# A change to a kernel

A Trainium2 kernel in Tile. Each change is traced through the code before it is run; then its result is given, and at the end why.

## The inputs

From the reference program:

~~~python
D_MODEL = 1024
BATCH = 1
SEQ = 256
DEPTH = 2
D_CONV = D_MODEL
CONV_WIDTH = 3
RET_HEADS = 4
RET_QK_DIM = 128
RET_V_DIM = 256
RET_QK = RET_HEADS * RET_QK_DIM
RET_V = RET_HEADS * RET_V_DIM
CHUNK = 128
ROPE_BASE = 10000.0
D_FF = 4 * D_MODEL
EPS = 1e-6
MAX_START = 1024
IN_SIZES = (D_CONV, D_CONV, D_CONV, RET_QK, RET_QK, RET_V, RET_V, D_MODEL, D_MODEL)
D_IN = 3 * D_CONV + 2 * RET_QK + 2 * RET_V + 2 * D_MODEL
kernel_name = "hybrid_conv_retention_gated_block"
_drawn_inputs = setup_inputs
def setup_inputs(seed: int = 0) -> dict:
    key = jax.random.key(seed)
    ks = jax.random.split(key, 14)
    f32 = jnp.float32
    def dense(k, fan_in, fan_out):
        return jax.random.normal(k, (DEPTH, fan_in, fan_out), f32) * (fan_in ** -0.5)
    def gain(k, shape):
        return 1.0 + 0.02 * jax.random.normal(k, shape, f32)
    x = jax.random.normal(ks[0], (BATCH, SEQ, D_MODEL), f32)
    start = jax.random.randint(ks[1], (BATCH, 1), 0, MAX_START, dtype=jnp.int32)
    positions = (start + jnp.arange(SEQ, dtype=jnp.int32)[None, :]).astype(jnp.int32)
    return {
        "x": x,
        "positions": positions,
        "norm_mix": gain(ks[2], (DEPTH, D_MODEL)),
        "w_in": dense(ks[3], D_MODEL, D_IN),
        "conv_w": jax.random.normal(ks[4], (DEPTH, CONV_WIDTH, D_CONV), f32) * (CONV_WIDTH ** -0.5),
        "w_conv_out": dense(ks[5], D_CONV, D_MODEL),
        "ret_norm": gain(ks[6], (DEPTH, RET_V)),
        "w_ret_out": dense(ks[7], RET_V, D_MODEL),
        "w_o": dense(ks[8], D_MODEL, D_MODEL),
        "norm_mlp": gain(ks[9], (DEPTH, D_MODEL)),
        "w_up": dense(ks[10], D_MODEL, D_FF),
        "w_down": dense(ks[11], D_FF, D_MODEL),
        "norm_final": gain(ks[12], (D_MODEL,)),
    }
def setup_inputs(seed=0):
    import zlib
    import numpy as np
    out = dict(_drawn_inputs(seed))
    spreads = {}
    factors = {'ret_norm': 6.841, 'norm_final': 8.36, 'norm_mlp': 3.237}
    for name, (base, spread) in spreads.items():
        noise = np.random.default_rng([zlib.crc32(name.encode()), seed]).standard_normal(out[name].shape)
        drawn = base * np.exp(spread * noise) if base else spread * noise
        out[name] = __import__('jax').numpy.asarray(drawn.astype(out[name].dtype))
    for name, factor in factors.items():
        out[name] = (out[name] * factor).astype(out[name].dtype)
    return out
~~~

## The kernel

This version passes the check below.

~~~python
import math
from contextlib import ExitStack
import numpy as np
import concourse.bass as bass
import concourse.tile as tile
from concourse import mybir
from concourse._compat import with_exitstack
from concourse.masks import make_identity
F32 = mybir.dt.float32
F32R = mybir.dt.float32r
BF16 = mybir.dt.bfloat16
I32 = mybir.dt.int32
AF = mybir.ActivationFunctionType
ALU = mybir.AluOpType
P = 128
D = 1024
T = 256
KT = D // P
DEPTH = 2
HEADS = 4
DFF = 4096
EPS = 1e-6
NPAIR = 4
BLK = KT * 2 * P
FIRST = (1, 1, 2, 4)
WARM = 8
Q0, K0, V0, G0, GA0, GB0 = 3072, 3584, 4096, 5120, 6144, 7168
IN_ORDER = (
    [("q", Q0), ("q", Q0 + 256), ("k", K0), ("k", K0 + 256)]
    + [("v", V0 + 256 * i) for i in range(4)]
    + [("g", G0 + 256 * i) for i in range(4)]
    + [(n, o + 256 * i) for i in range(4) for n, o in (("cc", 1024), ("cu", 2048), ("cb", 0))]
    + [("ga", GA0 + 256 * i) for i in range(4)]
    + [("gb", GB0 + 256 * i) for i in range(4)]
)
BLOCKS_PER_LAYER = 32 + 4 * 3 + 16 + 16
G_MIX, G_MLP, G_RET, W_CONV, PER_LAYER = 0, 8, 16, 24, 48
@with_exitstack
def trunk_kernel(ctx, tc, xT, pos, w, par, cst, mask, out):
    nc = tc.nc
    PS = bass.MemoryType.PSUM
    const = ctx.enter_context(tc.tile_pool(name="const", bufs=1))
    raw_p = ctx.enter_context(tc.tile_pool(name="raw", bufs=3))
    hi_p = ctx.enter_context(tc.tile_pool(name="whi", bufs=3))
    lo_p = ctx.enter_context(tc.tile_pool(name="wlo", bufs=3))
    s8 = ctx.enter_context(tc.tile_pool(name="s8", bufs=11))
    tmp = ctx.enter_context(tc.tile_pool(name="tmp", bufs=8))
    small = ctx.enter_context(tc.tile_pool(name="small", bufs=4))
    sums = ctx.enter_context(tc.tile_pool(name="sums", bufs=1))
    bc = ctx.enter_context(tc.tile_pool(name="bc", bufs=1))
    ps_main = ctx.enter_context(tc.tile_pool(name="ps_main", bufs=5, space=PS))
    ps_misc = ctx.enter_context(tc.tile_pool(name="ps_misc", bufs=3, space=PS))
    n_par = par.shape[1]
    x = const.tile([P, KT, T], F32, name="x")
    ident = const.tile([P, P], F32, name="ident")
    ones = const.tile([P, P], F32, name="ones")
    idle = const.tile([P, 2 * T], BF16, name="idle")
    par_sb = const.tile([P, n_par], F32, name="par_sb")
    cst_sb = const.tile([P, 2], F32, name="cst_sb")
    mask_sb = const.tile([P, HEADS, T], F32, name="mask_sb")
    cos_t = const.tile([P, T], F32, name="cos_t")
    sin_t = const.tile([P, T], F32, name="sin_t")
    def stile(name, dt=F32):
        return s8.tile([P, KT, T], dt, tag="s8", name=name)
    def t2(name, dt=F32):
        return tmp.tile([P, 2, T], dt, tag="tmp", name=name)
    def split_block(raw, hi, lo, s):
        nc.scalar.copy(hi[:, s], raw[:, s])
        nc.vector.tensor_tensor(out=lo[:, s], in0=raw[:, s], in1=hi[:, s].bitcast(F32), op=ALU.subtract)
    def block_tiles():
        raw = raw_p.tile([P, BLK], F32, tag="raw", name="raw")
        whi = hi_p.tile([P, BLK], F32R, tag="whi", name="whi")
        wlo = lo_p.tile([P, BLK], F32R, tag="wlo", name="wlo")
        return raw, whi, wlo
    def load_block(i):
        raw, whi, wlo = block_tiles()
        nc.sync.dma_start(out=raw, in_=w[i])
        for p in range(2):
            split_block(raw, whi, wlo, slice(p * BLK // 2, (p + 1) * BLK // 2))
        return whi, wlo
    cnt = [0]
    ready = []
    def next_block(width=2 * P):
        i = cnt[0]
        cnt[0] += 1
        parts = ready.pop() if ready else load_block(i)
        return tuple(t.rearrange("p (k n) -> p k n", n=width) for t in parts)
    waiting = []
    def later(n, fn, *args):
        waiting.append([cnt[0] + n, fn, args])
    def run_waiting(everything=False):
        while True:
            due = [e for e in waiting if everything or e[0] <= cnt[0]]
            if not due:
                return
            waiting.remove(due[0])
            due[0][1](*due[0][2])
    def three(o, a, b, s, e, skip=True):
        (ah, al), (bh, bl) = a, b
        nc.tensor.matmul(o, lhsT=ah, rhs=bh, start=s, stop=False, skip_group_check=skip)
        nc.tensor.matmul(o, lhsT=ah, rhs=bl, start=False, stop=False, skip_group_check=skip)
        nc.tensor.matmul(o, lhsT=al, rhs=bh, start=False, stop=e, skip_group_check=skip)
    def proj(act, n_blocks=1):
        ps = ps_main.tile([P, 2, T], F32, tag="mm", name="ps")
        for b in range(n_blocks):
            whi, wlo = next_block()
            ahi, alo = act[b]
            for k in range(KT):
                for j in range(2):
                    c = slice(j * P, (j + 1) * P)
                    three(
                        ps[:, j, :], (whi[:, k, c], wlo[:, k, c]), (ahi[:, k, :], alo[:, k, :]),
                        b == 0 and k == 0 and j == 0, b == n_blocks - 1 and k == KT - 1,
                    )
            run_waiting()
        return ps
    def proj_one(act, n_blocks=2):
        ps = ps_main.tile([P, T], F32, tag="mm", name="ps1")
        n = 2 * KT
        for b in range(n_blocks):
            whi, wlo = next_block(P)
            for k in range(n):
                ahi, alo = act[(b * n + k) // KT]
                three(
                    ps, (whi[:, k, :], wlo[:, k, :]), (ahi[:, k % KT, :], alo[:, k % KT, :]),
                    b == 0 and k == 0, b == n_blocks - 1 and k == n - 1,
                )
            run_waiting()
        return ps
    def proj_tokens(act):
        ps = ps_main.tile([P, 2, T], F32, tag="mm", name="ps")
        whi, wlo = next_block()
        ahi, alo = act
        for k in range(KT):
            for j in range(2):
                c = slice(j * P, (j + 1) * P)
                (o, s, e) = (ps[:, j, :], k == 0 and j == 0, k == KT - 1)
                nc.tensor.matmul(o, lhsT=ahi[:, k, c], rhs=whi[:, k, :], start=s, stop=False, skip_group_check=True)
                nc.tensor.matmul(o, lhsT=ahi[:, k, c], rhs=wlo[:, k, :], start=False, stop=False, skip_group_check=True)
                nc.tensor.matmul(o, lhsT=alo[:, k, c], rhs=whi[:, k, :], start=False, stop=e, skip_group_check=True)
        run_waiting()
        return ps
    def split(src, hi, lo):
        nc.scalar.copy(hi, src)
        nc.vector.tensor_tensor(out=lo, in0=src, in1=hi.bitcast(F32), op=ALU.subtract)
    def rsqrt(y, v, scale, alloc):
        m, a = alloc("rs_m"), alloc("rs_a")
        yi = y.bitcast(I32)
        nc.vector.tensor_scalar(out=m, in0=v, scalar1=scale, scalar2=EPS, op0=ALU.mult, op1=ALU.add)
        nc.vector.tensor_scalar(
            out=yi, in0=m.bitcast(I32), scalar1=-0.5, scalar2=float(0x5F3759DF), op0=ALU.mult, op1=ALU.add
        )
        for _ in range(3):
            nc.vector.tensor_tensor(out=a, in0=y, in1=y, op=ALU.mult)
            nc.vector.scalar_tensor_tensor(out=a, in0=a, scalar=-0.5, in1=m, op0=ALU.mult, op1=ALU.mult)
            nc.vector.scalar_tensor_tensor(out=y, in0=a, scalar=1.5, in1=y, op0=ALU.add, op1=ALU.mult)
    def column_sums(o, src):
        nc.tensor.matmul(o, lhsT=ones, rhs=src, start=True, stop=True)
    class Norm:
        def __init__(self, gain, name):
            self.gain, self.name = gain, name
            self.sum = sums.tile([P, 2, T], F32, tag="sum", name=f"{name}_sum")
            if gain is not None:
                self.hi = stile(f"{name}_hi", F32R)
                self.lo = stile(f"{name}_lo", F32R)
        def split(self, k):
            g = self.gain[:, k:k + 1]
            nc.scalar.activation(self.hi[:, k, :], x[:, k, :], AF.Copy, scale=g)
            nc.vector.scalar_tensor_tensor(
                out=self.lo[:, k, :], in0=x[:, k, :], scalar=g, in1=self.hi[:, k, :].bitcast(F32),
                op0=ALU.mult, op1=ALU.subtract,
            )
        def square(self, p):
            s = slice(2 * p, 2 * p + 2)
            if p == 0:
                nc.scalar.activation(self.sum, x[:, s, :], AF.Square)
            else:
                sq = t2("sq")
                nc.scalar.activation(sq, x[:, s, :], AF.Square)
                nc.gpsimd.tensor_tensor(out=self.sum, in0=self.sum, in1=sq, op=ALU.add)
        def pair(self, p):
            for k in (2 * p, 2 * p + 1):
                self.split(k)
            self.square(p)
        def total(self):
            nc.gpsimd.tensor_tensor(
                out=self.sum[:, 0, :], in0=self.sum[:, 0, :], in1=self.sum[:, 1, :], op=ALU.add
            )
            st = ps_misc.tile([P, T], F32, tag="misc", name=f"{self.name}_st")
            column_sums(st, self.sum[:, 0, :])
            return st
    def gains(layer, at, n=KT):
        o = layer * PER_LAYER + at
        return par_sb[:, o:o + n]
    def both(t):
        return t.unsqueeze(1).broadcast_to([t.shape[0], 2, T])
    nc.vector.memset(idle, 0.0)
    nc.scalar.dma_start(out=par_sb, in_=par)
    norm = Norm(gains(0, G_MIX), "mix0")
    first = block_tiles()
    k0 = 0
    for n in FIRST:
        s = slice(k0 * 2 * P, (k0 + n) * 2 * P)
        nc.sync.dma_start(out=x[:, k0:k0 + n, :], in_=xT[:, k0:k0 + n, :])
        nc.sync.dma_start(out=first[0][:, s], in_=w[0, :, s])
        k0 += n
    for k in range(KT):
        norm.split(k)
        split_block(*first, slice(k * 2 * P, (k + 1) * 2 * P))
    ready.append(first[1:])
    warm = ps_misc.tile([P, 2 * T], F32, tag="misc", name="warm")
    for _ in range(WARM):
        nc.tensor.matmul(warm, lhsT=idle[:, :P], rhs=idle, start=True, stop=True)
    nc.gpsimd.dma_start(out=cst_sb, in_=cst)
    pos_i = const.tile([P, T], I32, name="pos_i")
    nc.gpsimd.dma_start(out=pos_i, in_=pos.broadcast_to([P, T]))
    nc.gpsimd.dma_start(out=mask_sb, in_=mask)
    make_identity(nc, ident)
    nc.gpsimd.memset(ones, 1.0)
    def rotation_tables():
        ang, n_, r, u, v = (tmp.tile([P, T], F32, tag="tmp", name=nm) for nm in ("ang", "turns", "red", "sh", "ch"))
        nc.vector.tensor_copy(ang, pos_i)
        nc.vector.tensor_scalar(out=ang, in0=ang, scalar1=cst_sb[:, 0:1], scalar2=None, op0=ALU.mult)
        big = 12582912.0
        nc.vector.tensor_scalar(
            out=n_, in0=ang, scalar1=1.0 / (2 * math.pi), scalar2=big, op0=ALU.mult, op1=ALU.add
        )
        nc.vector.tensor_scalar(out=n_, in0=n_, scalar1=big, scalar2=None, op0=ALU.subtract)
        c1, c2 = 6.0, 0.28125
        c3 = float(np.float32(round((2 * math.pi - c1 - c2) * 2.0 ** 17) / 2.0 ** 17))
        c4 = float(np.float32(2 * math.pi - c1 - c2 - c3))
        src = ang
        for c in (c1, c2, c3, c4):
            nc.vector.scalar_tensor_tensor(out=r, in0=n_, scalar=-c, in1=src, op0=ALU.mult, op1=ALU.add)
            src = r
        nc.scalar.activation(u, r, AF.Sin, scale=0.5)
        nc.vector.tensor_scalar(out=r, in0=r, scalar1=-1.0, scalar2=None, op0=ALU.mult)
        nc.vector.scalar_tensor_tensor(out=n_, in0=r, scalar=-1.0, in1=r, op0=ALU.mult, op1=ALU.max)
        nc.vector.tensor_scalar(
            out=n_, in0=n_, scalar1=-0.5, scalar2=math.pi / 2, op0=ALU.mult, op1=ALU.add
        )
        nc.scalar.activation(v, n_, AF.Sin)
        nc.vector.tensor_tensor(out=sin_t, in0=u, in1=v, op=ALU.mult)
        nc.vector.tensor_scalar(
            out=sin_t, in0=sin_t, scalar1=cst_sb[:, 1:2], scalar2=None, op0=ALU.mult
        )
        nc.vector.tensor_tensor(out=cos_t, in0=u, in1=u, op=ALU.mult)
        nc.vector.tensor_scalar(out=cos_t, in0=cos_t, scalar1=-2.0, scalar2=1.0, op0=ALU.mult, op1=ALU.add)
    for layer in range(DEPTH):
        act = [(norm.hi, norm.lo)]
        rr, rr2, cosq, sinq, cosk, sink = (
            bc.tile([P, T], F32, tag=n, name=n) for n in ("rr", "rr2", "cosq", "sinq", "cosk", "sink")
        )
        def factors(norm=norm):
            rsqrt(rr, norm.total(), 1.0 / D, lambda n: tmp.tile([P, T], F32, tag="tmp", name=n))
            nc.vector.tensor_tensor(out=rr2, in0=rr, in1=rr, op=ALU.mult)
            nc.vector.tensor_tensor(out=cosq, in0=cos_t, in1=rr, op=ALU.mult)
            nc.vector.tensor_tensor(out=sinq, in0=sin_t, in1=rr, op=ALU.mult)
            nc.gpsimd.tensor_tensor(out=cosk, in0=cos_t, in1=rr2, op=ALU.mult)
            nc.gpsimd.tensor_tensor(out=sink, in0=sin_t, in1=rr2, op=ALU.mult)
        if layer == 0:
            def begin():
                for p in range(NPAIR):
                    norm.square(p)
                rotation_tables()
                factors()
            later(1, begin)
        else:
            later(1, factors)
        qk = stile("qk")
        vt = s8.tile([P, 2, HEADS, T], F32, tag="s8", name="vt")
        sg = stile("sg")
        ta = tb = None
        yc_hi, yc_lo = stile("yc_hi", F32R), stile("yc_lo", F32R)
        yr_hi = yr_lo = None
        sc = None
        seen = {}
        def rotate(p, ps, cosr, sinr):
            d = qk[:, 2 * p:2 * p + 2, :]
            nc.vector.tensor_tensor(out=d, in0=ps, in1=both(cosr), op=ALU.mult)
            w_ = t2("rot")
            nc.vector.tensor_tensor(out=w_[0:64], in0=ps[64:128], in1=both(sinr[64:128, :]), op=ALU.mult)
            nc.vector.tensor_tensor(out=w_[64:128], in0=ps[0:64], in1=both(sinr[0:64, :]), op=ALU.mult)
            nc.gpsimd.tensor_tensor(out=d, in0=d, in1=w_, op=ALU.add)
        def value(h, ps):
            mu = small.tile([P, 2], F32, tag="mu", name="mu")
            nc.vector.tensor_reduce(out=mu, in_=ps, axis=mybir.AxisListType.X, op=ALU.add)
            nc.vector.tensor_scalar(out=mu, in0=mu, scalar1=1.0 / T, scalar2=None, op0=ALU.mult)
            for c in range(2):
                nc.vector.tensor_scalar(
                    out=vt[:, c, h, :], in0=ps[:, c, :], scalar1=mu[:, c:c + 1], scalar2=None, op0=ALU.subtract
                )
        def gate(p, ps):
            gr, th = t2("gr"), t2("th")
            nc.vector.tensor_tensor(out=gr, in0=ps, in1=both(rr), op=ALU.mult)
            nc.scalar.activation(th, gr, AF.Tanh, scale=0.5)
            nc.vector.scalar_tensor_tensor(
                out=sg[:, 2 * p:2 * p + 2, :], in0=th, scalar=1.0, in1=gr, op0=ALU.add, op1=ALU.mult
            )
        def merge_gate(dst, p, ps):
            d = dst[:, 2 * p:2 * p + 2, :]
            nc.vector.tensor_tensor(out=d, in0=ps, in1=both(rr), op=ALU.mult)
            nc.scalar.activation(d, d, AF.Tanh, scale=0.5)
        def conv_in(p, ps_u, z):
            nc.vector.tensor_tensor(out=z, in0=ps_u, in1=z, op=ALU.mult)
            acc = t2("acc")
            for j in range(2):
                k = 2 * p + j
                w0, w1, w2 = (gains(layer, W_CONV + KT * i + k, 1) for i in range(3))
                nc.scalar.activation(acc[:, j, :], z[:, j, :], AF.Copy, scale=w2)
                nc.vector.scalar_tensor_tensor(
                    out=acc[:, j, 1:], in0=z[:, j, :T - 1], scalar=w1, in1=acc[:, j, 1:], op0=ALU.mult, op1=ALU.add
                )
                nc.vector.scalar_tensor_tensor(
                    out=acc[:, j, 2:], in0=z[:, j, :T - 2], scalar=w0, in1=acc[:, j, 2:], op0=ALU.mult, op1=ALU.add
                )
            nc.gpsimd.tensor_tensor(out=acc, in0=acc, in1=both(rr), op=ALU.mult)
            return acc
        def conv_out(p, ps_b, acc):
            y = t2("y")
            nc.vector.tensor_tensor(out=y, in0=ps_b, in1=acc, op=ALU.mult)
            s = slice(2 * p, 2 * p + 2)
            split(y, yc_hi[:, s, :], yc_lo[:, s, :])
        def scores(h):
            ps = ps_misc.tile([P, T + P], F32, tag="misc", name="sc_ps")
            q, k = qk[:, h, :], qk[:, HEADS + h, :]
            nc.tensor.matmul(ps[:, :T], lhsT=k[:, :P], rhs=q, start=True, stop=True)
            nc.tensor.matmul(ps[:, T:], lhsT=k[:, P:], rhs=q[:, P:], start=True, stop=True)
            nc.vector.tensor_tensor(out=sc[:, h, :T], in0=ps[:, :T], in1=mask_sb[:, h, :], op=ALU.mult)
            nc.vector.tensor_tensor(out=sc[:, h, T:], in0=ps[:, T:], in1=mask_sb[:, h, :P], op=ALU.mult)
        def mix_values(h):
            ps = ps_misc.tile([P, 2, T], F32, tag="misc", name="o_ps")
            for j in range(2):
                c = slice(j * P, (j + 1) * P)
                nc.tensor.matmul(
                    ps[:, j, :], lhsT=vt[:, 0, h, c], rhs=sc[:, h, :T], start=True, stop=False, skip_group_check=True
                )
                nc.tensor.matmul(
                    ps[:, j, P:], lhsT=vt[:, 1, h, c], rhs=sc[:, h, T:], start=False, stop=True, skip_group_check=True
                )
            sq = t2("osq")
            nc.scalar.activation(sq, ps, AF.Square)
            s = slice(2 * h, 2 * h + 2)
            nc.vector.tensor_tensor(out=sg[:, s, :], in0=ps, in1=sg[:, s, :], op=ALU.mult)
            nc.gpsimd.tensor_tensor(out=osq[:, h, :], in0=sq[:, 0, :], in1=sq[:, 1, :], op=ALU.add)
        def head_out(i):
            st = ps_misc.tile([P, 2, T], F32, tag="misc", name="var_ps")
            column_sums(st, osq[:, 2 * i:2 * i + 2, :])
            rs = t2("rs")
            rsqrt(rs, st, 1.0 / T, t2)
            for h in range(2 * i, 2 * i + 2):
                y = t2("yr")
                for j in range(2):
                    nc.vector.scalar_tensor_tensor(
                        out=y[:, j, :], in0=sg[:, 2 * h + j, :], scalar=hg[:, 2 * h + j:2 * h + j + 1],
                        in1=rs[:, h - 2 * i, :], op0=ALU.mult, op1=ALU.mult,
                    )
                s = slice(2 * h, 2 * h + 2)
                split(y, yr_hi[:, s, :], yr_lo[:, s, :])
        hg = small.tile([P, KT], F32, tag="hg", name="hg")
        nc.gpsimd.tensor_scalar(out=hg, in0=gains(layer, G_RET), scalar1=0.5, scalar2=None, op0=ALU.mult)
        z = acc = None
        for name, _ in IN_ORDER:
            n = seen[name] = seen.get(name, -1) + 1
            if name == "v":
                value(n, proj_tokens(act[0]))
                continue
            if name == "cc" and n == 0:
                sc = s8.tile([P, HEADS, T + P], F32, tag="s8", name="sc")
                for h in range(HEADS):
                    later(1 + h, scores, h)
            elif name == "cu" and n == 1:
                osq = s8.tile([P, HEADS, T], F32, tag="osq", bufs=1, name="osq")
                for h in range(HEADS):
                    later(1 + h, mix_values, h)
            elif name == "cc" and n == 3:
                yr_hi, yr_lo = stile("yr_hi", F32R), stile("yr_lo", F32R)
                later(1, head_out, 0)
                later(2, head_out, 1)
            ps = proj(act)
            if name == "q":
                rotate(n, ps, cosq, sinq)
            elif name == "k":
                rotate(n + 2, ps, cosk, sink)
            elif name == "g":
                gate(n, ps)
            elif name == "cc":
                z = t2("z")
                nc.vector.tensor_tensor(out=z, in0=ps, in1=both(rr2), op=ALU.mult)
            elif name == "cu":
                acc = conv_in(n, ps, z)
            elif name == "cb":
                conv_out(n, ps, acc)
            elif name == "ga":
                ta = stile("ta") if n == 0 else ta
                merge_gate(ta, n, ps)
            elif name == "gb":
                tb = stile("tb") if n == 0 else tb
                merge_gate(tb, n, ps)
        for p in range(NPAIR):
            s = slice(2 * p, 2 * p + 2)
            ps = proj([(yc_hi, yc_lo)])
            nc.vector.scalar_tensor_tensor(
                out=ta[:, s, :], in0=ta[:, s, :], scalar=1.0, in1=ps, op0=ALU.add, op1=ALU.mult
            )
        mg_hi, mg_lo = stile("mg_hi", F32R), stile("mg_lo", F32R)
        for p in range(NPAIR):
            s = slice(2 * p, 2 * p + 2)
            ps = proj([(yr_hi, yr_lo)])
            nc.vector.scalar_tensor_tensor(
                out=tb[:, s, :], in0=tb[:, s, :], scalar=1.0, in1=ps, op0=ALU.add, op1=ALU.mult
            )
            m = t2("m")
            nc.vector.tensor_tensor(out=m, in0=ta[:, s, :], in1=tb[:, s, :], op=ALU.add)
            split(m, mg_hi[:, s, :], mg_lo[:, s, :])
        norm = Norm(gains(layer, G_MLP), f"mlp{layer}")
        for p in range(NPAIR):
            s = slice(2 * p, 2 * p + 2)
            ps = proj([(mg_hi, mg_lo)])
            nc.vector.scalar_tensor_tensor(
                out=x[:, s, :], in0=ps, scalar=0.5, in1=x[:, s, :], op0=ALU.mult, op1=ALU.add
            )
            norm.pair(p)
        rr2 = bc.tile([P, T], F32, tag="rr2", name="rr2m")
        def mlp_factor(norm=norm, rr2=rr2):
            st = norm.total()
            nc.vector.tensor_scalar(out=rr2, in0=st, scalar1=1.0 / D, scalar2=EPS, op0=ALU.mult, op1=ALU.add)
            nc.vector.reciprocal(rr2, rr2)
        later(1, mlp_factor)
        ups = []
        for p in range(DFF // 256):
            if p % 4 == 0:
                ups.append((stile("u_hi", F32R), stile("u_lo", F32R)))
            s = slice(2 * (p % 4), 2 * (p % 4) + 2)
            ps = proj([(norm.hi, norm.lo)])
            rl = t2("rl")
            nc.scalar.activation(rl, ps, AF.Relu)
            u = t2("u")
            nc.gpsimd.tensor_tensor(out=u, in0=rl, in1=rl, op=ALU.mult)
            split(u, ups[-1][0][:, s, :], ups[-1][1][:, s, :])
        last = layer == DEPTH - 1
        norm = Norm(None if last else gains(layer + 1, G_MIX), f"mix{layer + 1}")
        for p in range(NPAIR - last):
            s = slice(2 * p, 2 * p + 2)
            ps = proj(ups, 4)
            d = t2("d")
            nc.vector.tensor_tensor(out=d, in0=ps, in1=both(rr2), op=ALU.mult)
            nc.vector.tensor_tensor(out=x[:, s, :], in0=x[:, s, :], in1=d, op=ALU.add)
            norm.pair(p) if not last else norm.square(p)
    gf = par_sb[:, DEPTH * PER_LAYER:DEPTH * PER_LAYER + KT]
    o = stile("o")
    st = ps_misc.tile([P, 2], F32, tag="misc", name="st")
    def sums_of(sq, start, stop):
        for c in range(2):
            nc.tensor.matmul(
                st[:, c:c + 1], lhsT=sq[:, c * P:(c + 1) * P], rhs=ones[:, 0:1],
                start=start and c == 0, stop=stop, skip_group_check=True,
            )
    def weigh(k):
        nc.scalar.activation(o[:, k, :], x[:, k, :], AF.Copy, scale=gf[:, k:k + 1])
    for k in range(KT - 2):
        weigh(k)
    nc.gpsimd.tensor_tensor(out=norm.sum[:, 0, :], in0=norm.sum[:, 0, :], in1=norm.sum[:, 1, :], op=ALU.add)
    later(2, sums_of, norm.sum[:, 0, :], True, False)
    for k in (KT - 2, KT - 1):
        ps = proj_one(ups)
        d, sq = (tmp.tile([P, T], F32, tag="tmp", name=n) for n in ("d1", "sq1"))
        nc.vector.tensor_tensor(out=d, in0=ps, in1=rr2, op=ALU.mult)
        nc.vector.tensor_tensor(out=x[:, k, :], in0=x[:, k, :], in1=d, op=ALU.add)
        nc.scalar.activation(sq, x[:, k, :], AF.Square)
        weigh(k)
        if k == KT - 2:
            later(1, sums_of, sq, False, False)
        else:
            sums_of(sq, False, True)
    r = small.tile([P, 2], F32, tag="r", name="r")
    rsqrt(r, st, 1.0 / D, lambda n: small.tile([P, 2], F32, tag=n, name=n))
    rb = ps_misc.tile([P, T], F32, tag="misc", name="rb")
    for c in range(2):
        nc.tensor.matmul(
            rb[:, c * P:(c + 1) * P], lhsT=r[:, c:c + 1].broadcast_to([P, P]), rhs=ident, start=True, stop=True
        )
    rs = tmp.tile([P, T], F32, tag="tmp", name="rs1")
    nc.scalar.copy(rs, rb)
    for k0, n, mul, store in (
        (0, 1, nc.gpsimd, nc.gpsimd), (2, 2, nc.vector, nc.sync), (1, 1, nc.gpsimd, nc.gpsimd),
        (4, 2, nc.vector, nc.scalar), (6, 2, nc.vector, nc.sync),
    ):
        s = slice(k0, k0 + n)
        src = rs if mul is nc.gpsimd else rb
        mul.tensor_tensor(out=o[:, s, :], in0=o[:, s, :], in1=src.unsqueeze(1).broadcast_to([P, n, T]), op=ALU.mult)
        store.dma_start(out=out[:, s, :], in_=o[:, s, :])
def _feature_tiles(a):
    a = a.reshape(a.shape[:-1] + (KT, P))
    return np.moveaxis(a, -1, 0)
def _blocks(w, starts, width=256):
    out = []
    for r in range(0, w.shape[0], D):
        out.append(
            np.stack([w[r:r + D, c:c + width].reshape(KT, P, width).transpose(1, 0, 2).reshape(P, -1) for c in starts])
        )
    return out
def _constants():
    half = P // 2
    freq = (10000.0 ** (-np.arange(half, dtype=np.float64) / half)).astype(np.float32)
    cst = np.empty((P, 2), np.float32)
    cst[:, 0] = np.concatenate([freq, freq])
    cst[:half, 1], cst[half:, 1] = 2.0, -2.0
    lg = np.log1p(-np.exp2(-5.0 - np.arange(HEADS, dtype=np.float64)))
    rel = np.arange(T)[None, :] - np.arange(P)[:, None]
    m = np.where(rel[:, None, :] >= 0, np.exp(lg[None, :, None] * np.maximum(rel, 0)[:, None, :]), 0.0)
    return cst, (m * P ** -0.5).astype(np.float32)
def kernel(x, positions, norm_mix, w_in, conv_w, w_conv_out, ret_norm, w_ret_out, w_o, norm_mlp, w_up, w_down, norm_final):
    import concourse.bacc as bacc
    from concourse.bass_utils import run_bass_kernel_spmd
    f = lambda a: np.asarray(a)
    x, positions = f(x), f(positions)
    xT = np.ascontiguousarray(x[0].T.reshape(KT, P, T).transpose(1, 0, 2))
    blocks = []
    quarter = [256 * i for i in range(NPAIR)]
    for l in range(DEPTH):
        blocks += _blocks(f(w_in)[l], [c for _, c in IN_ORDER])
        for m in (w_conv_out, w_ret_out, w_o):
            blocks += _blocks(f(m)[l], quarter)
        blocks += _blocks(f(w_up)[l], [256 * i for i in range(DFF // 256)])
        down = np.stack(_blocks(f(w_down)[l], quarter)).transpose(1, 0, 2, 3)
        if l == DEPTH - 1:
            down, tail = down[:NPAIR - 1], down[NPAIR - 1].reshape(2, 2, P, KT, 2, P)
            blocks.append(down.reshape(-1, P, BLK))
            blocks.append(tail.transpose(4, 0, 2, 1, 3, 5).reshape(-1, P, BLK))
        else:
            blocks.append(down.reshape(-1, P, BLK))
    w = np.concatenate(blocks)
    par = []
    for l in range(DEPTH):
        par += [_feature_tiles(f(a)[l]) for a in (norm_mix, norm_mlp, ret_norm)]
        par.append(_feature_tiles(f(conv_w)[l]).reshape(P, -1))
    par.append(_feature_tiles(f(norm_final)))
    cst, mask = _constants()
    arrays = {
        "xT": xT, "pos": positions.reshape(1, T), "w": w, "par": np.ascontiguousarray(np.concatenate(par, axis=1)),
        "cst": cst, "mask": mask,
    }
    nc = bacc.Bacc("TRN2", target_bir_lowering=False, num_devices=1)
    args = [
        nc.dram_tensor(n, a.shape, mybir.dt.from_np(a.dtype), kind="ExternalInput").ap() for n, a in arrays.items()
    ]
    args.append(nc.dram_tensor("out", (P, KT, T), F32, kind="ExternalOutput").ap())
    with tile.TileContext(nc) as tc:
        trunk_kernel(tc, *args)
    r = run_bass_kernel_spmd(nc, [arrays], core_ids=[0])
    o = r.results[0]["out"]
    return np.ascontiguousarray(o.transpose(1, 0, 2).reshape(D, T).T).reshape(1, T, D)
~~~

## The check

Each version is built for the chip and then run in the instruction-level simulator with its race detector on. The run must end, and the outputs must be finite and agree with the reference within bounds. A version can fail by a data race, a semaphore race, a deadlock, NaN or inf, wrong values, a read of memory that it has not written, or a refusal by the build. The simulator fills memory that was never written with NaN and refuses most reads of bytes that still belong to an earlier tile. Tile gives a tile its slot at its first write; tiles of one tag take their slots in the order in which the code first writes them, while other ready work may be reordered; a deadlock over slots is found when the kernel is built. The race detector takes semaphore waits and drains, with what follows from them, as order. Queue order serves between TensorE's matmuls and transposes, except in the row-tile case below; on another engine it does not order a compute instruction's write after an earlier compute instruction's read, whatever the distance. It also counts as data races, when nothing orders them, two engines on one PSUM bank and 32-partition quadrant, reads included; two matmuls from different row tiles of one tiling mode into one bank and quadrant; and two Pool instructions in which different Q7 cores both read or both write the same 16 partitions, the cores being counted from each operand's start partition. A wait on an engine's compute instruction covers its earlier compute instructions. Most reads of SBUF or PSUM bytes last written under another tensor's name are refused, padding included.

## Change 1, to the kernel above

~~~diff
--- before.py
+++ after.py
@@ -22,8 +22,8 @@
 EPS = 1e-6
 NPAIR = 4
 BLK = KT * 2 * P
-FIRST = (1, 1, 2, 4)
-WARM = 8
+FIRST = ((1, 1, 2, 4), (2, 2, 4))
+WARM = 9
 Q0, K0, V0, G0, GA0, GB0 = 3072, 3584, 4096, 5120, 6144, 7168
 IN_ORDER = (
     [("q", Q0), ("q", Q0 + 256), ("k", K0), ("k", K0 + 256)]
@@ -53,7 +53,10 @@
     n_par = par.shape[1]
     x = const.tile([P, KT, T], F32, name="x")
     ident = const.tile([P, P], F32, name="ident")
-    ones = const.tile([P, P], F32, name="ones")
+    eps = const.tile([P, 1], F32, name="eps")
+    eps2 = const.tile([P, 1], F32, name="eps2")
+    ones = const.tile([P, P], F32R, name="ones")
+    ones_f = const.tile([P, P], F32, name="ones_f")
     idle = const.tile([P, 2 * T], BF16, name="idle")
     par_sb = const.tile([P, n_par], F32, name="par_sb")
     cst_sb = const.tile([P, 2], F32, name="cst_sb")
@@ -143,6 +146,10 @@
     def split(src, hi, lo):
         nc.scalar.copy(hi, src)
         nc.vector.tensor_tensor(out=lo, in0=src, in1=hi.bitcast(F32), op=ALU.subtract)
+    def newton(y, a, m):
+        nc.vector.tensor_tensor(out=a, in0=y, in1=y, op=ALU.mult)
+        nc.vector.scalar_tensor_tensor(out=a, in0=a, scalar=-0.5, in1=m, op0=ALU.mult, op1=ALU.mult)
+        nc.vector.scalar_tensor_tensor(out=y, in0=a, scalar=1.5, in1=y, op0=ALU.add, op1=ALU.mult)
     def rsqrt(y, v, scale, alloc):
         m, a = alloc("rs_m"), alloc("rs_a")
         yi = y.bitcast(I32)
@@ -151,11 +158,12 @@
             out=yi, in0=m.bitcast(I32), scalar1=-0.5, scalar2=float(0x5F3759DF), op0=ALU.mult, op1=ALU.add
         )
         for _ in range(3):
-            nc.vector.tensor_tensor(out=a, in0=y, in1=y, op=ALU.mult)
-            nc.vector.scalar_tensor_tensor(out=a, in0=a, scalar=-0.5, in1=m, op0=ALU.mult, op1=ALU.mult)
-            nc.vector.scalar_tensor_tensor(out=y, in0=a, scalar=1.5, in1=y, op0=ALU.add, op1=ALU.mult)
+            newton(y, a, m)
     def column_sums(o, src):
-        nc.tensor.matmul(o, lhsT=ones, rhs=src, start=True, stop=True)
+        hi, lo = (tmp.tile(list(src.shape), F32R, tag="tmp", name=n) for n in ("sum_hi", "sum_lo"))
+        split(src, hi, lo)
+        nc.tensor.matmul(o, lhsT=ones, rhs=hi, start=True, stop=False)
+        nc.tensor.matmul(o, lhsT=ones, rhs=lo, start=False, stop=True)
     class Norm:
         def __init__(self, gain, name):
             self.gain, self.name = gain, name
@@ -195,28 +203,38 @@
     def both(t):
         return t.unsqueeze(1).broadcast_to([t.shape[0], 2, T])
     nc.vector.memset(idle, 0.0)
+    nc.vector.memset(eps, EPS)
+    nc.scalar.activation(eps2, eps, AF.Square)
     nc.scalar.dma_start(out=par_sb, in_=par)
     norm = Norm(gains(0, G_MIX), "mix0")
-    first = block_tiles()
+    begun = [block_tiles() for _ in FIRST]
     k0 = 0
-    for n in FIRST:
+    for n in FIRST[0]:
         s = slice(k0 * 2 * P, (k0 + n) * 2 * P)
         nc.sync.dma_start(out=x[:, k0:k0 + n, :], in_=xT[:, k0:k0 + n, :])
-        nc.sync.dma_start(out=first[0][:, s], in_=w[0, :, s])
+        nc.sync.dma_start(out=begun[0][0][:, s], in_=w[0, :, s])
+        k0 += n
+    k0 = 0
+    for n in FIRST[1]:
+        s = slice(k0 * 2 * P, (k0 + n) * 2 * P)
+        nc.sync.dma_start(out=begun[1][0][:, s], in_=w[1, :, s])
         k0 += n
     for k in range(KT):
         norm.split(k)
-        split_block(*first, slice(k * 2 * P, (k + 1) * 2 * P))
-    ready.append(first[1:])
+        split_block(*begun[0], slice(k * 2 * P, (k + 1) * 2 * P))
+    for k in range(0, KT, 2):
+        split_block(*begun[1], slice(k * 2 * P, (k + 2) * 2 * P))
+    ready.extend(b[1:] for b in reversed(begun))
     warm = ps_misc.tile([P, 2 * T], F32, tag="misc", name="warm")
     for _ in range(WARM):
         nc.tensor.matmul(warm, lhsT=idle[:, :P], rhs=idle, start=True, stop=True)
-    nc.gpsimd.dma_start(out=cst_sb, in_=cst)
+    make_identity(nc, ident)
+    nc.gpsimd.memset(ones_f, 1.0)
+    nc.gpsimd.tensor_copy(ones, ones_f)
     pos_i = const.tile([P, T], I32, name="pos_i")
-    nc.gpsimd.dma_start(out=pos_i, in_=pos.broadcast_to([P, T]))
-    nc.gpsimd.dma_start(out=mask_sb, in_=mask)
-    make_identity(nc, ident)
-    nc.gpsimd.memset(ones, 1.0)
+    def late_loads():
+        nc.sync.dma_start(out=cst_sb, in_=cst)
+        nc.sync.dma_start(out=pos_i, in_=pos.broadcast_to([P, T]))
     def rotation_tables():
         ang, n_, r, u, v = (tmp.tile([P, T], F32, tag="tmp", name=nm) for nm in ("ang", "turns", "red", "sh", "ch"))
         nc.vector.tensor_copy(ang, pos_i)
@@ -260,13 +278,13 @@
             nc.gpsimd.tensor_tensor(out=sink, in0=sin_t, in1=rr2, op=ALU.mult)
         if layer == 0:
             def begin():
+                late_loads()
                 for p in range(NPAIR):
                     norm.square(p)
                 rotation_tables()
-                factors()
             later(1, begin)
-        else:
-            later(1, factors)
+            later(2, nc.sync.dma_start, mask_sb, mask)
+        later(3, factors)
         qk = stile("qk")
         vt = s8.tile([P, 2, HEADS, T], F32, tag="s8", name="vt")
         sg = stile("sg")
@@ -436,16 +454,15 @@
             rl = t2("rl")
             nc.scalar.activation(rl, ps, AF.Relu)
             u = t2("u")
-            nc.gpsimd.tensor_tensor(out=u, in0=rl, in1=rl, op=ALU.mult)
+            nc.gpsimd.tensor_tensor(out=u, in0=rl, in1=both(rr2), op=ALU.mult)
+            nc.gpsimd.tensor_tensor(out=u, in0=u, in1=rl, op=ALU.mult)
             split(u, ups[-1][0][:, s, :], ups[-1][1][:, s, :])
         last = layer == DEPTH - 1
         norm = Norm(None if last else gains(layer + 1, G_MIX), f"mix{layer + 1}")
         for p in range(NPAIR - last):
             s = slice(2 * p, 2 * p + 2)
             ps = proj(ups, 4)
-            d = t2("d")
-            nc.vector.tensor_tensor(out=d, in0=ps, in1=both(rr2), op=ALU.mult)
-            nc.vector.tensor_tensor(out=x[:, s, :], in0=x[:, s, :], in1=d, op=ALU.add)
+            nc.vector.tensor_tensor(out=x[:, s, :], in0=ps, in1=x[:, s, :], op=ALU.add)
             norm.pair(p) if not last else norm.square(p)
     gf = par_sb[:, DEPTH * PER_LAYER:DEPTH * PER_LAYER + KT]
     o = stile("o")
@@ -453,42 +470,42 @@
     def sums_of(sq, start, stop):
         for c in range(2):
             nc.tensor.matmul(
-                st[:, c:c + 1], lhsT=sq[:, c * P:(c + 1) * P], rhs=ones[:, 0:1],
+                st[:, c:c + 1], lhsT=sq[:, c * P:(c + 1) * P], rhs=ones_f[:, 0:1],
                 start=start and c == 0, stop=stop, skip_group_check=True,
             )
     def weigh(k):
         nc.scalar.activation(o[:, k, :], x[:, k, :], AF.Copy, scale=gf[:, k:k + 1])
     for k in range(KT - 2):
         weigh(k)
+    nc.scalar.activation(eps2, eps, AF.Sqrt)
     nc.gpsimd.tensor_tensor(out=norm.sum[:, 0, :], in0=norm.sum[:, 0, :], in1=norm.sum[:, 1, :], op=ALU.add)
     later(2, sums_of, norm.sum[:, 0, :], True, False)
     for k in (KT - 2, KT - 1):
         ps = proj_one(ups)
-        d, sq = (tmp.tile([P, T], F32, tag="tmp", name=n) for n in ("d1", "sq1"))
-        nc.vector.tensor_tensor(out=d, in0=ps, in1=rr2, op=ALU.mult)
-        nc.vector.tensor_tensor(out=x[:, k, :], in0=x[:, k, :], in1=d, op=ALU.add)
+        sq = tmp.tile([P, T], F32, tag="tmp", name="sq1")
+        nc.vector.tensor_tensor(out=x[:, k, :], in0=ps, in1=x[:, k, :], op=ALU.add)
         nc.scalar.activation(sq, x[:, k, :], AF.Square)
         weigh(k)
         if k == KT - 2:
             later(1, sums_of, sq, False, False)
         else:
             sums_of(sq, False, True)
-    r = small.tile([P, 2], F32, tag="r", name="r")
-    rsqrt(r, st, 1.0 / D, lambda n: small.tile([P, 2], F32, tag=n, name=n))
+    m, r, a = (small.tile([P, 2], F32, tag=n, name=n) for n in ("fin_m", "fin_r", "fin_a"))
+    nc.scalar.activation(r, st, AF.Sqrt, scale=1.0 / D, bias=eps)
+    nc.vector.tensor_scalar(out=m, in0=st, scalar1=1.0 / D, scalar2=EPS, op0=ALU.mult, op1=ALU.add)
+    nc.vector.reciprocal(r, r)
+    newton(r, a, m)
     rb = ps_misc.tile([P, T], F32, tag="misc", name="rb")
     for c in range(2):
         nc.tensor.matmul(
             rb[:, c * P:(c + 1) * P], lhsT=r[:, c:c + 1].broadcast_to([P, P]), rhs=ident, start=True, stop=True
         )
-    rs = tmp.tile([P, T], F32, tag="tmp", name="rs1")
-    nc.scalar.copy(rs, rb)
     for k0, n, mul, store in (
-        (0, 1, nc.gpsimd, nc.gpsimd), (2, 2, nc.vector, nc.sync), (1, 1, nc.gpsimd, nc.gpsimd),
-        (4, 2, nc.vector, nc.scalar), (6, 2, nc.vector, nc.sync),
+        (0, 1, nc.gpsimd, nc.scalar), (2, 2, nc.vector, nc.sync), (1, 1, nc.gpsimd, nc.scalar),
+        (4, 2, nc.vector, nc.sync), (6, 2, nc.vector, nc.sync),
     ):
         s = slice(k0, k0 + n)
-        src = rs if mul is nc.gpsimd else rb
-        mul.tensor_tensor(out=o[:, s, :], in0=o[:, s, :], in1=src.unsqueeze(1).broadcast_to([P, n, T]), op=ALU.mult)
+        mul.tensor_tensor(out=o[:, s, :], in0=o[:, s, :], in1=rb.unsqueeze(1).broadcast_to([P, n, T]), op=ALU.mult)
         store.dma_start(out=out[:, s, :], in_=o[:, s, :])
 def _feature_tiles(a):
     a = a.reshape(a.shape[:-1] + (KT, P))
~~~

### Trace

1. Diff hunks in order.
- Constants: `FIRST` becomes two tuples, `WARM` 9.
- Const pool: `eps`, `eps2` [P,1]; `ones` becomes F32R; `ones_f` is F32.
- `newton(y, a, m)` is factored out of `rsqrt`.
- `column_sums`: two tiles of tag `tmp`, a split, then two matmuls into one group.
- Prologue: two blocks preloaded, `ready` extended; gpsimd DMAs removed; `late_loads` on sync.
- Layer start: `factors` is queued by `later(3, factors)`; the mask load by `later(2, ...)`.
- MLP: `u = rl*rr2*rl`; the scaling by `rr2` leaves the down projection.
- Tail: `ones_f` in `sums_of`; `eps2` Sqrt; `r` by Sqrt, reciprocal and one Newton step; `rs` removed; the last multiplies all read `rb`.

2. Preload. The `FIRST[0]` trips have n=1,1,2,4 and cover k=0..7. The `FIRST[1]` trips have n=2,2,4, with column slices 0:512, 512:1024, 1024:2048 of `w[1]`, the whole BLK of 2048. Splits of block 1 use k=0,2,4,6 with 512 columns each, also the whole. `ready.extend(b[1:] for b in reversed(begun))` leaves block 0 last, and `ready.pop()` takes it for cnt 0, then block 1 for cnt 1, then `load_block(2)`. The order matches `w`. Three slots per tag hold two begun blocks. This closes.

3. `eps`: `nc.vector.memset(eps, EPS)` comes before the Square read and before the bias read. `eps2` is only written, twice by ScalarE, and never read. `ones_f` is memset before `tensor_copy(ones, ones_f)`; the copy reads the same partitions per Q7 core as it writes, and Tile adds the wait. Every [P,P] value 1.0 is exact in F32R. Closed.

4. `column_sums`. For `norm.total()`, src is `[P, T]`; for `head_out`, `[P, 2, T]`, 512 fp32 = one bank. hi starts the group and lo adds with `start=False`; both cover the same columns. Operands are both F32R. `tmp` has 8 slots of 2 KiB. In `head_out`, the hi/lo tiles are written and read before `rs`, `rs_m` and `rs_a` are needed, so they free up without a cycle. Closed.

5. Newton and tail numerics: `r = sqrt(st/D + eps)`, reciprocal, then `y*(1.5 - 0.5*m*y*y)` with m = st/D+eps. The Trainium skill's ScalarE page measures sqrt within 58 ULP over [1,2), which one Newton step reduces further. `st` is read by ScalarE and VectorE in the same bank; Tile orders same-bank pairs of engines. Closed.

6. MLP algebra. Before, the output was relu²·down·rr2, where rr2 = 1/(mean+eps) is per token. Now `u = rl*rr2*rl`, with rr2 per column of the token axis, so the down projection carries it. `mlp_factor` is queued by `later(1, ...)` and runs in `run_waiting()` within the first up `proj`, before `u` of p=0. It writes `rr2` before that read. Both gpsimd operands are SBUF: `rl` is a ScalarE output. Closed.

7. Position of `factors`. Does anything read its tiles earlier? Layer 0 starts at cnt=0, so the waiting list is begin at 1, mask at 2, factors at 3. First trip: `proj(act)` raises cnt to 1, and `run_waiting()` takes only `begin`, which now no longer calls `factors()`. Next, `rotate(n, ps, cosq, sinq)` with n=0 issues `nc.vector.tensor_tensor(out=d, in0=ps, in1=both(cosr), ...)`. `cosq` has no writer at that point: its only writer is inside `factors`, and the `bc` tile is fresh. Second trip: cnt=2, the mask load is due, and `rotate(1, ...)` reads `cosq` and `sinq` again without a writer. Third trip: cnt=3, `factors` writes them, and `rotate(2, ps, cosk, sink)` is served.

8. Could another line close step 7? `rotate` is called directly, not through `later`, and the hunk offsets (+18 before and after the middle section) show no edit in `rotate` or in the IN_ORDER loop. Layer 1 does the same at cnt+1 and cnt+2 with new `bc` tiles. So the first two q blocks multiply by tiles whose first write is later in code order. That is an unwritten read, on every schedule, provided the kernel gets as far as running.

9. Mask: `later(2, nc.sync.dma_start, mask_sb, mask)` passes out and in positionally. It is traced at the second projection, far ahead of `scores`, due only after the first `cc`. `late_loads` is traced ahead of `rotation_tables`, so `pos_i` and `cst_sb` have writers. Closed.

10. Final multiplies. `rb = ps_misc.tile([P, T], F32, tag="misc", ...)` lies in PSUM. Before, `src = rs if mul is nc.gpsimd else rb` kept Pool on the SBUF copy `rs`. Now the first tuple `(0, 1, nc.gpsimd, nc.scalar)` gives `nc.gpsimd.tensor_tensor(out=o[:, 0:1, :], in0=o[:, 0:1, :], in1=rb...)`, and tuple three repeats it for k=1. The Trainium skill's PSUM page says GpSimd has no PSUM read or write port and that a GpSimd op with a PSUM operand fails the back end's verifier. The engine is named explicitly, so no engine choice avoids it.

11. Weighing. Two faults are certain: `cosq`/`sinq` read before `factors` writes them, and two Pool instructions with PSUM operand `rb`. The second is an illegal operand, settled while building, before any simulated read. The first would show as an unwritten read, at run time, and is the main rival. The forecast is a build refusal over the Pool read of PSUM.

Verdict before the run: the build refuses it (chance of passing: 2 in 100).

### Result

The version was refused by the build.

~~~text
ValueError: I-9899 (InstTensorTensor): ins[1], tensor 'rb_9896', is in PSUM, which the Pool engine (nc.gpsimd) cannot read or write, and the compiler refuses it. Issue this instruction on nc.vector or nc.scalar, or give it a tensor in SBUF
  line 567, in kernel: trunk_kernel(tc, *args)
  line 508, in trunk_kernel: mul.tensor_tensor(out=o[:, s, :], in0=o[:, s, :], in1=rb.unsqueeze(1).broadcast_to([P, n, T]), op=ALU.mult)
~~~

## Trying a fix

Step 10 found the refused operand: `rb_9896`, `ins[1]` of the InstTensorTensor I-9899 at line 508, is `rb` in PSUM, read by `nc.gpsimd`. The two Pool tuples must move to VectorE, which keeps `rs` removed. Step 7's hidden slip also needs mending: both q rotations must be traced after `factors` at cnt+3.

~~~diff
--- before.py
+++ after.py
@@ -398,5 +398,5 @@
             ps = proj(act)
             if name == "q":
-                rotate(n, ps, cosq, sinq)
+                later(2 - n, rotate, n, ps, cosq, sinq)
             elif name == "k":
                 rotate(n + 2, ps, cosk, sink)
@@ -502,5 +502,5 @@
         )
     for k0, n, mul, store in (
-        (0, 1, nc.gpsimd, nc.scalar), (2, 2, nc.vector, nc.sync), (1, 1, nc.gpsimd, nc.scalar),
+        (0, 1, nc.vector, nc.scalar), (2, 2, nc.vector, nc.sync), (1, 1, nc.vector, nc.scalar),
         (4, 2, nc.vector, nc.sync), (6, 2, nc.vector, nc.sync),
     ):
~~~

All final multiplies read `rb` on VectorE, which can read PSUM. Both q rotations fall due at layer start + 3, listed behind `factors`, so `cosq` and `sinq` are written first; the k rotation follows. Three `ps_main` tiles are then live out of five, and `qk` is still first written before `vt`. The remaining risk is a fault elsewhere in the large change, such as an F32R operand rule or the Sqrt tail, that the refusal hid. Chance of passing: 86 in 100.

The patched version passed the check.

The run confirms that the patched version builds and passes, so the patch cures both faults for the check; nothing was run on a chip. No run tested the rotation hunk alone. The cause's "must move to VectorE" is too strong: restoring `rs` and its `src` selection is another place to mend. The patch gives up Pool's share of the final multiplies and holds two `ps_main` tiles longer.

## Why change 1 failed

The rule is in the message and in the Trainium skill's PSUM page: GpSimd can neither read nor write PSUM, and a GpSimd instruction with a PSUM operand is refused. Before the change, `nc.scalar.copy(rs, rb)` made an SBUF copy, and `src = rs if mul is nc.gpsimd else rb` kept Pool on it.

The order of `factors` and `rotate` falls under a separate rule: a tile's writer has to come before its reader in the code's order. Before the change, `factors` was issued inside the first projection of each layer, ahead of the first `rotate`.

On a chip. The build refuses this version, so no program exists and nothing reaches a chip.

The trace in hindsight. The forecast was right, and step 10 decided it with the true cause.

Steps 7 and 8 named a second fault, `cosq` and `sinq` read before any writer in code order. The failing version never got as far as a simulated read, since the build stopped at the Pool operand. The patched version does not have it: `later(2 - n, rotate, n, ps, cosq, sinq)` defers both q rotations until `factors` has been issued.

The refusal names only the operand `rb`, at an instruction issued after all the rotations, so it says nothing on the second fault. The pass shows that the two mends together suffice, not what the second fault would have raised alone.

To carry over. When a change removes an SBUF copy of a PSUM tile, check the engine of every instruction that read the copy. Any left on `nc.gpsimd` now has an operand that Pool cannot reach. When a change delays a writer, check that every reader still comes after it in the code's order.
